# A change to a kernel

A Trainium2 kernel in raw Bass. Each change is traced through the code before it is run; then its result is given, and at the end why.

## The inputs

From the reference program:

~~~python
D_MODEL = 1024
BATCH = 1
SEQ = 128
DEPTH = 1
DEC_BATCH = 1
DEC_SEQ = 1024
PAST_LEN = 256
GRID_W = 64
MIX_WIDTH = D_MODEL
HG_WIDTH = MIX_WIDTH // 2
HG_HEAD_DIM = 128
HG_HEADS = HG_WIDTH // HG_HEAD_DIM
ATT_WIDTH = MIX_WIDTH - HG_WIDTH
HEAD_DIM = 64
N_HEADS = ATT_WIDTH // HEAD_DIM
N_KV_HEADS = 2
KV_WIDTH = N_KV_HEADS * HEAD_DIM
IN_WIDTH = 5 * HG_WIDTH + ATT_WIDTH + 2 * KV_WIDTH
D_FF = 128 * ((8 * D_MODEL // 3 + 127) // 128)
CHUNK = 16
Q_BLOCK = 128
ROPE_THETA = 10000.0
N_MOD = 9
ALPHA = (2.0 * DEPTH) ** 0.25
BETA = (8.0 * DEPTH) ** -0.25
LN_EPS = 1e-6
RMS_EPS = 1e-6
f32 = jnp.float32
kernel_name = "hymba_hgrn2_gqa_macaron_deepnorm_prefix_dit_step"
_drawn_inputs = setup_inputs
def setup_inputs(seed: int = 0) -> dict:
    key = jax.random.key(seed)
    ks = jax.random.split(key, 24)
    nrm = lambda k, shape, scale: scale * jax.random.normal(k, shape, f32)
    d = D_MODEL
    col_scale = jnp.ones((IN_WIDTH,), f32)
    col_scale = col_scale.at[HG_WIDTH:2 * HG_WIDTH].set(BETA).at[IN_WIDTH - KV_WIDTH:].set(BETA)
    return {
        "x_prompt": nrm(ks[0], (BATCH, SEQ, d), 1.0),
        "x_sample": nrm(ks[1], (DEC_BATCH, DEC_SEQ, d), 1.0),
        "cache_k": nrm(ks[2], (DEC_BATCH, DEPTH, PAST_LEN, N_KV_HEADS, HEAD_DIM), 1.0),
        "cache_v": nrm(ks[3], (DEC_BATCH, DEPTH, PAST_LEN, N_KV_HEADS, HEAD_DIM), 0.5),
        "state_hgrn_fwd": nrm(ks[4], (DEC_BATCH, DEPTH, HG_HEADS, HG_HEAD_DIM, HG_HEAD_DIM), 0.5),
        "state_hgrn_bwd": nrm(ks[5], (DEC_BATCH, DEPTH, HG_HEADS, HG_HEAD_DIM, HG_HEAD_DIM), 0.5),
        "c": nrm(ks[6], (DEC_BATCH, d), 1.0),
        "c_ctx": nrm(ks[7], (d,), 1.0),
        "w_mod": nrm(ks[8], (DEPTH, d, N_MOD * d), 0.5 * d ** -0.5),
        "b_mod": nrm(ks[9], (DEPTH, N_MOD * d), 0.02),
        "w_ffn1_in": nrm(ks[10], (DEPTH, d, 2 * D_FF), BETA * d ** -0.5),
        "w_ffn1_out": nrm(ks[11], (DEPTH, D_FF, d), BETA * D_FF ** -0.5),
        "w_ffn2_in": nrm(ks[12], (DEPTH, d, 2 * D_FF), BETA * d ** -0.5),
        "w_ffn2_out": nrm(ks[13], (DEPTH, D_FF, d), BETA * D_FF ** -0.5),
        "w_in": nrm(ks[14], (DEPTH, d, IN_WIDTH), d ** -0.5) * col_scale,
        "w_out": nrm(ks[15], (DEPTH, MIX_WIDTH, d), BETA * MIX_WIDTH ** -0.5),
        "q_norm_g": 1.0 + nrm(ks[16], (DEPTH, HEAD_DIM), 0.05),
        "k_norm_g": 1.0 + nrm(ks[17], (DEPTH, HEAD_DIM), 0.05),
        "hg_norm_g": 1.0 + nrm(ks[18], (DEPTH, HG_WIDTH), 0.05),
        "lb_logits_fwd": nrm(ks[19], (DEPTH + 1, HG_WIDTH), 0.5),
        "lb_logits_bwd": nrm(ks[20], (DEPTH + 1, HG_WIDTH), 0.5),
        "ln_g": 1.0 + nrm(ks[21], (DEPTH, 3, d), 0.05),
        "ln_b": nrm(ks[22], (DEPTH, 3, d), 0.02),
    }
def setup_inputs(seed=0):
    import zlib
    import numpy as np
    out = dict(_drawn_inputs(seed))
    spreads = {}
    factors = {'cache_k': 8.0,
     'cache_v': 8.0,
     'state_hgrn_fwd': 8.0,
     'state_hgrn_bwd': 8.0,
     'w_ffn1_in': 3.286,
     'w_ffn1_out': 3.288,
     'w_ffn2_in': 3.384,
     'w_ffn2_out': 3.376,
     'q_norm_g': 8.0,
     'hg_norm_g': 8.0}
    for name, (base, spread) in spreads.items():
        noise = np.random.default_rng([zlib.crc32(name.encode()), seed]).standard_normal(out[name].shape)
        drawn = base * np.exp(spread * noise) if base else spread * noise
        out[name] = __import__('jax').numpy.asarray(drawn.astype(out[name].dtype))
    for name, factor in factors.items():
        out[name] = (out[name] * factor).astype(out[name].dtype)
    return out
~~~

## The kernel

This version passes the check below. Parts that the changes do not touch are left out, as marked.

~~~python
from contextlib import ExitStack
import numpy as np
import concourse.bass as bass
from concourse import mybir
ALU = mybir.AluOpType
ACT = mybir.ActivationFunctionType
F32 = mybir.dt.float32
F16 = mybir.dt.float16
F32R = mybir.dt.float32r
I32 = mybir.dt.int32
AX_X = mybir.AxisListType.X
P = 128
D = 1024
KT = D // P
N_LAT, N_CTX = 1024, 128
TOK = N_LAT + N_CTX
NT = TOK // P
CTX_T = N_LAT // P
CH = 384
NCH = TOK // CH
TPC = CH // P
FF = 2816
NB = FF // P
GB = 2
NG = NB // GB
HGW = 512
HGH = 4
NH, NKV, DH = 8, 2, 64
QW, KVW = NH * DH, NKV * DH
IN_W = 5 * HGW + QW + 2 * KVW
PAST = 256
GRID_W = 64
N_MOD = 9
ALPHA = 2.0 ** 0.25
EPS = 1e-6
EXPONENT = 0x7F800000
FULL = 2.0 ** -14
TINY = 1e-30
SCAN = 32
NSC = TOK // SCAN
LSC = N_LAT // SCAN
C_BMOD, C_LNG, C_LNB, C_C, C_CCTX, C_LBF, C_LBB, C_HGN, C_END = 0, 72, 96, 120, 128, 136, 144, 152, 156
# ... lines 43 to 48 stand in the diff
        self.nc, self.at = nc, base
    def __call__(self, name, shape, dt=F32):
        size = int(np.prod(shape[1:])) * (2 if dt == F16 else 4)
        t = self.nc.alloc_sbuf_tensor_at(name, shape, dt, offset=self.at)
        self.at += (size + 31) // 32 * 32
        assert self.at <= self.nc.sbuf_usable_end, (name, self.at, self.nc.sbuf_usable_end)
        return t
class Chain:
    def __init__(self, eng, sem):
        self.eng, self.sem, self.n = eng, sem, 0
    def __call__(self, ins):
        self.n += 1
        ins.then_inc(self.sem, 1)
        self.eng.wait_ge(self.sem, self.n)
class LoopChain(Chain):
    def begin(self, i, per, before=0):
        self.per, self.n, self.base = per, 0, i * per + before
    def __call__(self, ins):
        self.n += 1
        ins.then_inc(self.sem, 1)
        self.eng.wait_ge(self.sem, self.base + self.n)
    def end(self):
        assert self.n == self.per, self.n
def power_of_two(nc, link, bound, q, s):
    link(nc.vector.tensor_scalar(q.bitcast(I32), bound.bitcast(I32), EXPONENT, None, ALU.bitwise_and))
    link(nc.vector.tensor_scalar(q, q, TINY, FULL, ALU.max, ALU.mult))
    link(nc.vector.reciprocal(s, q))
def spread_max(nc, K, out, column):
    return nc.tensor.matmul(out, column.broadcast_to([P, P]), K.ident[:], start=True, stop=True)
def largest(nc, out, x):
    return nc.vector.tensor_reduce(out, x, AX_X, ALU.max, apply_absolute_value=True)
class Feed:
    def __init__(self, K, ctx, nc, tag, src, tmp, banks, scale_i, shift_i, chunks=((0, 3), (3, 6), (6, 9))):
        self.K, self.nc, self.src, self.tmp, self.banks = K, nc, src, tmp, banks
        self.scale_i, self.shift_i, self.chunks = scale_i, shift_i, chunks
        sem = lambda n: K.semaphore(f"{tag}_{n}")
        self.turned, self.affine, self.hi, self.lo = sem("turned"), sem("affine"), sem("feed_hi"), sem("feed_lo")
    def turn_piece(self, pe, c, k):
        n, nb = c * KT + k, len(self.banks)
        if n >= nb:
            pe.wait_ge(self.affine, n - nb + 1)
        for j, t in enumerate(range(*self.chunks[c])):
            last = self.nc.tensor.transpose(self.banks[n % nb][:, j * P:(j + 1) * P],
                                            self.src[:, t, k * P:(k + 1) * P], self.K.ident[:])
        last.then_inc(self.turned, 1)
    def turn(self, pe, wait_chunk):
        for c in range(len(self.chunks)):
            wait_chunk(c)
            for k in range(KT):
                self.turn_piece(pe, c, k)
    def scale_pieces(self, act, c, *pieces):
        K, nc, nb = self.K, self.nc, len(self.banks)
        a0, wide = self.chunks[c][0] * P, (self.chunks[c][1] - self.chunks[c][0]) * P
        cuts = [(0, wide, 0)] if self.chunks[c][1] < NT else [(0, wide - P, 0), (wide - P, wide, 1)]
        for k in pieces:
            n = c * KT + k
            act.wait_ge(self.turned, n + 1)
            if n >= 2:
                act.wait_ge(self.lo, n - 1)
            for a, b, v in cuts:
                last = nc.scalar.activation(self.tmp[n % 2][:, a:b], self.banks[n % nb][:, a:b], ACT.Identity,
                                            bias=K.mod[:, self.shift_i * KT + k, v:v + 1],
                                            scale=K.mod[:, self.scale_i * KT + k, v:v + 1])
            last.then_inc(self.affine, 1)
            act.wait_ge(self.affine, n + 1)
            nc.scalar.activation(K.A[0][:, k, a0:a0 + wide], self.tmp[n % 2][:, 0:wide], ACT.Copy).then_inc(self.hi, 1)
    def scale(self, act, chunks=None):
        for c in range(len(self.chunks)) if chunks is None else chunks:
            self.scale_pieces(act, c, *range(KT))
    def rest_pieces(self, dve, c, *pieces):
        K, nc = self.K, self.nc
        a0, wide = self.chunks[c][0] * P, (self.chunks[c][1] - self.chunks[c][0]) * P
# ... lines 121 to 127 left out
class Modulation:
# ... lines 129 to 133 left out
    def __init__(self, K, nc, place, banks):
        self.K, self.nc = K, nc
        sem = lambda n: K.semaphore(f"mod_{n}")
# ... lines 137 to 202 left out
    def constants(self, gp):
        nc, K = self.nc, self.K
        link = Chain(gp, self.picked)
# ... lines 206 to 364 left out
class Projections:
    CHUNKS = ((0, 1), (1, 3), (3, 6), (6, 9))
    W, NP, NH10 = 256, 3, NH + NKV
    def __init__(self, K, nc, place, banks, ring_at, odd_at, out_at):
        self.K, self.nc = K, nc
        W, NP, NH10 = self.W, self.NP, self.NH10
        sem = lambda n: K.semaphore(f"qkv_{n}")
# ... lines 372 to 389 left out
        self.raw_in, self.w_max, self.w_spread, self.w_scale, self.w_hi, self.w_lo = (
            sem(n) for n in ("w_loaded", "w_max", "w_max_spread", "w_scaled", "w_hi", "w_lo"))
# ... lines 392 to 408 left out
    def load_residuals(self, sp):
        sp.wait_ge(self.w_lo, 1)
# ... lines 411 to 414 left out
    def store(self, sp, old_h_read):
# ... lines 416 to 423 left out
        sp.dma_start(K.new_v, K.V[:, CTX_T, :]).then_inc(self.cached, 16)
        sp.wait_ge(self.roped, NT)
        sp.dma_start(K.new_k, K.QK[:, CTX_T, QW:]).then_inc(self.cached, 16)
# ... lines 427 to 433 left out
    def tensor(self, pe, down_tile):
# ... lines 435 to 439 left out
        def project(t, *parts):
            pe.wait_ge(feed.lo, KT * (self.chunk(t) + 1))
            for m in parts:
                u = t * self.NP + m
                if t == 0:
                    pe.wait_ge(self.w_lo, m + 1)
# ... lines 446 to 542 left out
    def weights_lo(self, dve):
        for m in range(self.NP):
            dve.wait_ge(self.w_hi, m + 1)
            self.nc.vector.scalar_tensor_tensor(self.w[m][1][:], self.raw[m][:], self.ws[:, m:m + 1], self.w[m][0][:],
                                                ALU.mult, ALU.subtract).then_inc(self.w_lo, 1)
    def start(self, dve):
        self.link = Chain(dve, self.chain)
    def bracket(self, dve, t):
# ... lines 551 to 554 left out
        self.link(nc.vector.tensor_tensor(Y[:, t, :], Y[:, t, :], self.gate[:, int(t == CTX_T), :], ALU.mult))
        nc.vector.scalar_tensor_tensor(Y[:, t, :], self.xs[t % 2][:], ALPHA, Y[:, t, :], ALU.mult, ALU.add).then_inc(self.res_used, 1)
    def vector(self, dve, py, hq, y_ready, y_added, done):
        nc, K, Y, feed, link, NH10 = self.nc, self.K, self.K.Y, self.feed, self.link, self.NH10
        def gated(t):
            part, v = self.part[t % 2], int(t == CTX_T)
# ... lines 561 to 652 left out
    def pool(self, gp):
        nc = self.nc
        link = Chain(gp, self.pchain)
        link(nc.gpsimd.memset(self.half[:], -0.5))
        def norm_root(t):
            gp.wait_ge(self.bn, t + 1)
            link(nc.gpsimd.tensor_scalar(self.rs[:, t:t + 1], self.mv[:, t, 1:2], EPS, None, ALU.add))
            nc.gpsimd.tensor_tensor(self.rs[:, t:t + 1], self.rs[:, t:t + 1], self.half[:, 0:1], ALU.pow).then_inc(self.rstd, 1)
        def qk_root(t):
            gp.wait_ge(self.summed, t + 1)
# ... lines 663 to 674 left out
class MixOut:
    def __init__(self, K, nc, place, banks, w_at, row_at, feed_at, res_at):
        self.K, self.nc = K, nc
        sem = lambda n: K.semaphore(f"mixout_{n}")
# ... lines 679 to 692 left out
        self.py, self.o_spread_to = banks[4:7], banks[0][:, 0:P]
# ... lines 694 to 697 left out
        self.w_hi, self.w_lo, self.o_hi, self.o_lo, self.y_ready, self.y_taken = (
            sem(n) for n in ("w_hi", "w_lo", "o_hi", "o_lo", "y_ready", "y_taken"))
# ... lines 700 to 708 left out
    def load_late(self, sp):
        K = self.K
        sp.wait_ge(self.w_lo, KT)
# ... lines 712 to 717 left out
    def tensor(self, pe, win_spread):
# ... lines 719 to 736 left out
        for k in range(KT):
            pe.wait_ge(self.w_lo, k + 1)
# ... lines 739 to 775 left out
    def splits(self, dve):
# ... lines 777 to 780 left out
        def w_rest(k):
            dve.wait_ge(self.w_hi, k + 1)
            nc.vector.scalar_tensor_tensor(self.w[1][:, k, :], self.raw[k][:], self.ws[:, k:k + 1], self.w[0][:, k, :],
                                           ALU.mult, ALU.subtract).then_inc(self.w_lo, 1)
# ... lines 785 to 805 left out
    def gated(self, dve, t, *halves):
        for half in halves:
            u, cols = 2 * t + half, slice(half * 512, (half + 1) * 512)
            dve.wait_ge(self.y_ready, u + 1)
            self.nc.vector.scalar_tensor_tensor(self.K.Y[:, t, cols], self.py[u % 3], self.oq[:], self.gate[:, int(t == CTX_T), cols],
# ... lines 811 to 876 left out
    def pool(self, gp):
        nc, link = self.nc, Chain(gp, self.pchain)
        link(nc.gpsimd.memset(self.half[:], -0.5))
        for t in range(NT):
            gp.wait_ge(self.bn, t + 1)
            link(nc.gpsimd.tensor_scalar(self.rs[:, t:t + 1], self.mv[:, t, 1:2], EPS, None, ALU.add))
            nc.gpsimd.tensor_tensor(self.rs[:, t:t + 1], self.rs[:, t:t + 1], self.half[:], ALU.pow).then_inc(self.rstd, 1)
class Ending:
    def __init__(self, K, nc, tag, place, ln_i, gate_i, out_dst):
        self.K, self.nc, self.ln_i, self.gate_i, self.out_dst = K, nc, ln_i, gate_i, out_dst
        sem = lambda n: K.semaphore(f"{tag}_{n}")
# ... lines 888 to 912 left out
    def pool(self, gp):
        nc = self.nc
        link = Chain(gp, self.pchain)
        link(nc.gpsimd.memset(self.half[:], -0.5))
        for t in range(NT):
            gp.wait_ge(self.bn, t + 1)
# ... lines 919 to 943 left out
def ffn_phase(nc, K, place, banks, tag, w_in, w_out, unit_i, first=False, out_dst=None):
    with ExitStack() as ctx:
        sem = lambda n: K.semaphore(f"{tag}_{n}")
# ... lines 947 to 971 left out
        pa, pu, py = banks[0:2], banks[2:4], banks[4:7]
# ... lines 973 to 1083 left out
        def _(pe):
# ... lines 1085 to 1114 left out
            def down_tile(i, t, bank_free=None):
                pe.wait_ge(h_lo, i * UPG + GB * (t // TPC + 1))
                for half in range(2):
# ... lines 1118 to 1122 left out
                    for b in range(GB):
                        for a, w in PASSES:
                            last = nc.tensor.matmul(py[m % 3], h[a][:, b, t * P:(t + 1) * P],
                                                    wout[w][:, b, 0 if mod else int(t == CTX_T), half * 512:(half + 1) * 512],
# ... lines 1127 to 1573 left out
                late.rest_pieces(dve, 0, 6, 7)
                win_max(2, 0, 1)
                mix.affine(dve, 2)
                product(0, 0, 0, 1, n=2)
                mix.affine(dve, 3, 4)
                product(0, 0, 0, 2, n=3)
                win_scale(2, 0)
                win_lo(2, 0)
                wout_scale(0)
                product(0, 0, 1, 1, n=4)
                wout_lo(0)
                mix.affine(dve, 5)
                product(0, 0, 1, 2, n=5)
                hidden_max(0)
                win_max(3, 1, 1)
                link.at = link.n
                per = 26
                link.begin(1, per, link.at - per)
                group(1, 1, 1, rows=True)
                link.end()
                with dve.Fori(2, NG - 1, 2) as i:
                    link.begin(i, per, link.at - per)
                    group(i, 0, i)
                    link.end()
                    link.begin(i + 1, per, link.at - per)
                    group(i + 1, 1, i + 1)
                    link.end()
                link.begin(NG - 1, per, link.at - per)
                last_group(NG - 1)
            if mod:
                hidden_scale(NG - 1, last=True)
                hidden_lo(NG - 1, 0)
                qkv.vector(dve, py, hq[:], y_ready, y_added, (NG - 1) * HPG)
        @block.gpsimd
        def _(gp):
            if mod:
                mod.constants(gp)
                qkv.pool(gp)
            else:
                mix.pool(gp)
                end.pool(gp)
def attention_phase(nc, K, place, banks):
    HPK = NH // NKV
    with ExitStack() as ctx:
        sem = lambda n: K.semaphore(f"att_{n}")
        NKT = 2 + NT
        LATK = 2 + CTX_T
        SC = DH ** -0.5
        NPT = 6
        NU = NT * NKV
        ks = [place(f"k_stack_{kv}", [P, NKT * P], F32R) for kv in range(NKV)]
        vs = place("v_hi_lo", [P, NKT, NKV, 2, DH], F32R)
        qT = [[place(f"qT_{i}_{x}", [P, HPK * P], F32R) for x in ("hi", "lo")] for i in range(2)]
        spare = Plan(nc, K.o_at)
        pr = [[(spare if i == 0 and s < 3 else place)(f"probs_{i}_{s}", [P, LATK * P]) for s in range(HPK)] for i in range(2)]
        assert spare.at <= K.o_at + 4 * HGH * TOK
        pt = [[place(f"probsT_{i}_{x}", [P, HPK * P], F32R) for x in ("hi", "lo")] for i in range(NPT)]
        ck, cv = place("cache_k_rows", [P, 2, KVW]), place("cache_v_rows", [P, 2, KVW])
        low = place("score_min", [P, 2, HPK])
        rsum, rinv = place("prob_sums", [P, 2, HPK]), place("prob_sum_inverse", [P, 2, HPK])
        lowh, rrow, osum = (place(n, [DH, HPK * P]) for n in ("pv_low_half", "inverse_rows", "pv_sum"))
        kk = [place(f"k_twice_{kv}", [P, NKT, 2, DH]) for kv in range(NKV)]
        qq = [place(f"q_twice_{i}", [P, HPK, 2, DH]) for i in range(2)]
        S5 = K.score_banks
        T = [banks[5], banks[6]]
        OB = banks[7]
        cache_in, q_twice, v_hi, v_lo, turned, hi, lo, rows = (
            sem(n) for n in ("cache_in", "q_twice", "v_hi", "v_lo", "turned", "hi", "lo", "rows_copied"))
        k_twice = [sem(f"k_twice_{kv}") for kv in range(NKV)]
        s_main, s_tail, s_min, ex, inverse = (sem(n) for n in ("scores", "score_tails", "score_min", "exp", "inverse"))
        pv, low_out, added, scaled = sem("pv"), sem("low_copied"), sem("o_added"), sem("o_scaled")
        next_in, next_max = sem("scan_w_loaded"), sem("scan_w_max")
# ... lines 1646 to 1654 stand in the diff
        for u in range(NU):
            order += [("p", u, n) for n in range(min(9, tiles[u]))]
            if u + 2 < NU:
                order.append(("q", u + 2, 0))
            order += [("p", u, n) for n in range(9, tiles[u])]
            order.append(("r", u, 0))
        place_of = {x: i for i, x in enumerate(order)}
        split_at = {x: sum(y[0] != "r" for y in order[:i + 1]) for i, x in enumerate(order)}
        def score_view(u, s):
            if not full(u):
                return S5[:, 1536 * (s % 2):1536 * (s % 2) + P]
            return S5[:, 1280 * (s % 2):1280 * (s % 2) + LATK * P]
        @block.sync
        def _(sp):
            sp.dma_start(ck[:], K.cache_k.rearrange("(t p) h d -> p t (h d)", p=P)).then_inc(cache_in, 16)
            sp.dma_start(cv[:], K.cache_v.rearrange("(t p) h d -> p t (h d)", p=P)).then_inc(cache_in, 16)
            wv = K.w_mix[0].rearrange("(k p) n -> p k n", p=P)
            for b in range(5):
                sp.dma_start(K.scan_raw[:, b], wv[:, :, SCAN_COLS[b]:SCAN_COLS[b] + P]).then_inc(next_in, 16)
        @block.tensor
        def _(pe):
            def bank_of(*x):
                i = place_of[x]
                if i >= 2:
                    kind, u, n = order[i - 2]
                    if kind == "r":
                        pe.wait_ge(rows, u + 1)
                    else:
                        pe.wait_ge(lo, split_at[order[i - 2]])
                return T[i % 2]
            def turn_keys(kv, b):
                if b == 0:
                    pe.wait_ge(k_twice[kv], 2)
                bank = bank_of("k", kv, b)
                for j, kt in enumerate(range(*KB[b])):
                    last = nc.tensor.transpose(bank[:, j * P:(j + 1) * P], kk[kv][:, kt].rearrange("p x d -> p (x d)"), K.ident[:])
                last.then_inc(turned, 1)
            def turn_queries(u):
                if u >= NU:
                    return
                pe.wait_ge(q_twice, u + 1)
                bank = bank_of("q", u, 0)
                for j in range(HPK):
                    last = nc.tensor.transpose(bank[:, j * P:(j + 1) * P], qq[u % 2][:, j].rearrange("p x d -> p (x d)"), K.ident[:])
                last.then_inc(turned, 1)
            def scores(u, s, col, key, width):
                for x in range(2):
                    last = nc.tensor.matmul(S5[:, col:col + width], qT[u % 2][x][:, s * P:(s + 1) * P],
                                            ks[u % NKV][:, key:key + width], start=(x == 0), stop=(x == 1))
                return last
            def main(u, s):
                if not 0 <= u < NU:
                    return
                h = u * HPK + s
                pe.wait_ge(lo, split_at["q", u, 0])
                if h >= 2:
                    pe.wait_ge(ex, h - 1)
                if not full(u):
                    scores(u, s, 1536 * (s % 2), (NKT - 1) * P, P).then_inc(s_main, 1)
                elif s % 2 == 0:
                    scores(u, s, 0, 0, 512)
                    scores(u, s, 512, 512, 512).then_inc(s_main, 1)
                else:
                    scores(u, s, 1536, 256, 512)
                    scores(u, s, 2048, 768, 512).then_inc(s_main, 1)
            def tails(u, pair):
                if not 0 <= u < NU or not full(u):
                    return
                h = u * HPK + 2 * pair
                pe.wait_ge(lo, split_at["q", u, 0])
                if h:
                    pe.wait_ge(ex, h)
                scores(u, 2 * pair, 1024, 1024, 256)
                scores(u, 2 * pair + 1, 1280, 0, 256).then_inc(s_tail, 1)
# ... lines 1729 to 1737 left out
            def values(u, n):
# ... lines 1739 to 1744 left out
                v = vs[:, keys(u)[n], u % NKV].rearrange("p x d -> p (x d)")
# ... lines 1746 to 1802 left out
        def _(act):
            def keys_hi(kv, b):
                i = place_of["k", kv, b]
                c0, wd = KB[b][0] * P, (KB[b][1] - KB[b][0]) * P
                act.wait_ge(turned, i + 1)
                nc.scalar.activation(ks[kv][:, c0:c0 + wd], T[i % 2][:, 0:wd], ACT.Copy).then_inc(hi, 1)
# ... lines 1809 to 1829 left out
                                     scale=-1.0, accum_out=rsum[:, u % 2, s:s + 1]).then_inc(ex, 1)
            def low_half(u):
                act.wait_ge(pv, first[u + 1])
                if u:
                    act.wait_ge(added, u)
                nc.scalar.copy(lowh[:], OB[DH:P, :]).then_inc(low_out, 1)
            nc.scalar.activation(kk[1][:, 2:NKT], K.QK[:, :, QW + DH:QW + 2 * DH].unsqueeze(2).broadcast_to([P, NT, 2, DH]),
                                 ACT.Copy).then_inc(k_twice[1], 1)
            act.wait_ge(cache_in, 32)
            nc.scalar.activation(kk[1][:, 0:2], ck[:, :, DH:2 * DH].unsqueeze(2).broadcast_to([P, 2, 2, DH]), ACT.Copy).then_inc(k_twice[1], 1)
            def copy_rows(u):
                i = place_of["r", u, 0]
                act.wait_ge(turned, i + 1)
                if u:
                    act.wait_ge(scaled, 2 * u)
                nc.scalar.copy(rrow[:], T[i % 2][0:DH, :]).then_inc(rows, 1)
            for b in range(3):
                keys_hi(0, b)
            queries_hi(0)
            keys_hi(1, 0)
            exponents(0, 0)
            keys_hi(1, 1)
            exponents(0, 1)
            keys_hi(1, 2)
            queries_hi(1)
            exponents(0, 2)
            nc.scalar.activation(vs[:, 0:2, :, 0, :], cv[:].rearrange("p t (h d) -> p t h d", h=NKV), ACT.Copy).then_inc(v_hi, 1)
            nc.scalar.activation(vs[:, 2:NKT, :, 0, :], K.V[:].rearrange("p t (h d) -> p t h d", h=NKV), ACT.Copy).then_inc(v_hi, 1)
            exponents(0, 3)
            exponents(1, 0)
            for u in range(NU):
                probs_hi(u, 0)
                probs_hi(u, 1)
                probs_hi(u, 2)
                probs_hi(u, 3)
                exponents(u + 1, 1)
                probs_hi(u, 4)
                probs_hi(u, 5)
                probs_hi(u, 6)
                probs_hi(u, 7)
                exponents(u + 1, 2)
                probs_hi(u, 8)
                queries_hi(u + 2)
                exponents(u + 1, 3)
                probs_hi(u, 9)
                copy_rows(u)
                exponents(u + 2, 0)
                low_half(u)
        @block.vector
        def _(dve):
            def keys_lo(kv, b):
                i = place_of["k", kv, b]
                c0, wd = KB[b][0] * P, (KB[b][1] - KB[b][0]) * P
                dve.wait_ge(hi, split_at["k", kv, b])
                nc.vector.tensor_tensor(ks[kv][DH:P, c0:c0 + wd], T[i % 2][DH:P, 0:wd], ks[kv][DH:P, c0:c0 + wd].bitcast(F32),
                                        ALU.subtract).then_inc(lo, 1)
            def queries_lo(u):
                if u >= NU:
                    return
                i = place_of["q", u, 0]
                dve.wait_ge(hi, split_at["q", u, 0])
                nc.vector.scalar_tensor_tensor(qT[u % 2][1][:], T[i % 2], -SC, qT[u % 2][0][:].bitcast(F32),
                                               ALU.mult, ALU.subtract).then_inc(lo, 1)
            def probs_lo(u, n):
                if n >= tiles[u]:
                    return
                i, g = place_of["p", u, n], first[u] + n
                dve.wait_ge(hi, split_at["p", u, n])
                nc.vector.tensor_tensor(pt[g % NPT][1][:], T[i % 2], pt[g % NPT][0][:].bitcast(F32), ALU.subtract).then_inc(lo, 1)
            def least(u, s):
                if u >= NU:
                    return
# ... lines 1902 to 1908 stand in the diff
            def inverses(u):
                if u >= NU:
                    return
                dve.wait_ge(ex, (u + 1) * HPK)
                nc.vector.reciprocal(rinv[:, u % 2, :], rsum[:, u % 2, :]).then_inc(inverse, 1)
            def next_weight_max(b):
                dve.wait_ge(next_in, 16 * 5)
                largest(nc, K.scan_rmax[:, b:b + 1], K.scan_raw[:, b].rearrange("p k n -> p (k n)")).then_inc(next_max, 1)
            def add_halves(u):
                dve.wait_ge(low_out, u + 1)
                if u:
                    dve.wait_ge(scaled, 2 * u)
                nc.vector.tensor_tensor(osum[:], OB[0:DH, :], lowh[:], ALU.add).then_inc(added, 1)
            nc.vector.tensor_copy(kk[0][:, 2:NKT], K.QK[:, :, QW:QW + DH].unsqueeze(2).broadcast_to([P, NT, 2, DH])).then_inc(k_twice[0], 1)
            dve.wait_ge(cache_in, 32)
            nc.vector.tensor_copy(kk[0][:, 0:2], ck[:, :, 0:DH].unsqueeze(2).broadcast_to([P, 2, 2, DH])).then_inc(k_twice[0], 1)
            for b in range(3):
                keys_lo(0, b)
            queries_lo(0)
            keys_lo(1, 0)
            least(0, 0)
            keys_lo(1, 1)
            least(0, 1)
            keys_lo(1, 2)
            queries_lo(1)
            least(0, 2)
            least(0, 3)
            dve.wait_ge(v_hi, 2)
            nc.vector.tensor_tensor(vs[:, 0:2, :, 1, :], cv[:].rearrange("p t (h d) -> p t h d", h=NKV),
                                    vs[:, 0:2, :, 0, :].bitcast(F32), ALU.subtract).then_inc(v_lo, 1)
            nc.vector.tensor_tensor(vs[:, 2:NKT, :, 1, :], K.V[:].rearrange("p t (h d) -> p t h d", h=NKV),
                                    vs[:, 2:NKT, :, 0, :].bitcast(F32), ALU.subtract).then_inc(v_lo, 1)
            inverses(0)
            least(1, 0)
            for u in range(NU):
                probs_lo(u, 0)
                probs_lo(u, 1)
                least(u + 1, 1)
                probs_lo(u, 2)
                probs_lo(u, 3)
                probs_lo(u, 4)
                probs_lo(u, 5)
                least(u + 1, 2)
                probs_lo(u, 6)
                probs_lo(u, 7)
                least(u + 1, 3)
                queries_lo(u + 2)
                probs_lo(u, 8)
                least(u + 2, 0)
                inverses(u + 1)
                probs_lo(u, 9)
                add_halves(u)
                if NU - 7 <= u < NU - 2:
                    next_weight_max(u - NU + 7)
        @block.gpsimd
        def _(gp):
            def double(u):
                if u >= NU:
# ... lines 1967 to 1973 stand in the diff
            double(1)
            for u in range(NU):
                double(u + 2)
# ... lines 1977 to 1983 stand in the diff
                                            heads(osum), heads(rrow), ALU.mult).then_inc(scaled, 1)
                    gp.wait_ge(scaled, 2 * u + par + 1)
def view_chunks(x):
    return x[:].rearrange("p (c s) -> p c s", s=SCAN)
def hgrn_phase(nc, K, place, banks):
    with ExitStack() as ctx:
        sem = lambda n: K.semaphore(f"scan_{n}")
        raw, rmax = K.scan_raw, K.scan_rmax
        W = [[place(f"scan_w_{s}_{x}", [P, KT, P], F16) for x in ("hi", "lo")] for s in range(4)]
        wmax, wq = place("scan_w_max", [P, 5]), place("scan_w_unit", [P, 5])
        ws, winv = ([place(f"scan_w_{n}_{i}", [P, 5]) for i in range(2)] for n in ("scale", "inverse"))
        spread = place("scan_w_max_spread", [P, 5 * P])
        q, acc = place("scan_q", [P, TOK]), place("scan_out", [P, TOK])
        v = [place(f"scan_v_{i}", [P, NT, P]) for i in range(2)]
        vb = place("scan_v_blocks", [P, NT, P // SCAN, P])
        kT = place("ke_turned", [P, 4 * P])
        B = [[place(f"scan_buf_{d}_{i}", [P, TOK]) for i in range(4)] for d in range(2)]
        nb = place("scan_norm", [P, TOK])
        S = place("states", [P, NSC, P])
        am = [place(f"weights_{i}", [P, 4 * P]) for i in range(2)]
        reset = place("scan_reset", [P, CH])
        mask = [place(f"mask_{d}", [P, P]) for d in range(2)]
        ones = place("ones", [P, P])
        zero = place("zero_state", [P, P])
        eps = place("scan_eps", [P, 1])
        init = [place(f"init_state_{d}", [P, P]) for d in range(2)]
        fin = [place(f"final_state_{d}", [P, P]) for d in range(2)]
        sc = [place(f"chunk_sums_{d}", [P, 3, NSC]) for d in range(2)]
        lb = place("lower_bounds", [P, 3, 2, HGH])
        cur = place("head_cols", [P, 6])
        proj, tr, ub, ab, ob = banks[0:3], banks[3], banks[4:6], banks[6], banks[7]
        (raw_in, w_hi, w_lo, acc_p, left, lbs, ready, head) = (
            sem(n) for n in ("w_loaded", "w_hi", "w_lo", "projected", "left_psum", "lb_ready", "consts_ready", "head_cols"))
        (logf, sums, sums_e, dev, e_dev, factors) = (
            sem(n) for n in ("logf", "sums", "sums_exp", "deviation", "deviation_exp", "factors"))
        (kt_s, kb_s, vb_s, a_s, am_s, u_s, st_s, o_s, oe_s) = (
            sem(n) for n in ("ke_turned", "ke_copied", "v_blocks", "weights", "weights_masked", "updates", "states", "out", "out_taken"))
        init_in, fin_s, sq_s, rs_s = (sem(n) for n in ("init_loaded", "final_ready", "squares", "rstd"))
        stored, chain, pchain = sem("states_stored"), sem("chain"), sem("pool_chain")
        mix_in = [sem(f"mixout_w_loaded_{i}") for i in range(3)]
        mix_parts = ((0, 2, 3), (1, 4), (5, 6, 7))
        first_max, w_turned = K.wide[3][:, 0:5 * P], sem("first_w_max_spread")
        w_max, w_stored, w_spread, w_scale = sem("w_max"), sem("w_max_stored"), sem("w_max_loaded"), sem("w_scaled")
        wv = K.w_mix[0].rearrange("(k p) n -> p k n", p=P)
        V_, G_, F0, Q_, F1 = range(5)
        NBLK = 5
        COLS = SCAN_COLS
        COUNT = [NT, NCH, NCH, NCH, NCH]
        SLOT = [0, 1, 2, 3, 1]
        rounds = [[[0, 1, 2, 3], [4, 5, 6, 7], [8]], [[7, 6, 5, 4], [3, 2, 1, 0], [8]]]
        RPH, TPH = 6, 2 * NT
        CPT = P // SCAN
        ring = [(0, b, i) for b in range(NBLK) for i in range(COUNT[b])]
        for h in range(HGH):
            n = h + 1
            parts = [[(n, V_, i) for i in range(3)], [(h - 1, "norm", i) for i in range(NCH)], [(n, V_, i) for i in range(3, NT)],
                     [(n, b, i) for b in (G_, F0, Q_, F1) for i in range(NCH)]]
            ring += [x for part in parts for x in part if (x[1] == "norm" and h) or (x[1] != "norm" and n < HGH)]
        ring += [(HGH - 1, "norm", i) for i in range(NCH)]
        ring_at = {x: i for i, x in enumerate(ring)}
        split_at = [(0, V_), (0, G_), (0, F0), (0, Q_), (0, F1), (1, V_), (1, F0), (1, Q_)]
        for n in range(1, HGH):
            split_at += [(n, G_), (n, F1)] + ([(n + 1, V_), (n + 1, F0), (n + 1, Q_)] if n + 1 < HGH else [])
        split_at = {x: i for i, x in enumerate(split_at)}
        def before(d, c):
            if c == (0, LSC - 1)[d]:
                return init[d][:]
            if c == (LSC, NSC - 1)[d]:
                return zero[:]
            return S[:, c, :]
        def after(d, c):
            if c == (LSC - 1, 0)[d]:
# ... lines 2056 to 2060 left out
        @block.sync
        def _(sp):
            def initial(h):
                for d, src in enumerate((K.state_f, K.state_b)):
                    sp.dma_start(init[d][:], src[bass.ds(h, 1)].rearrange("o k v -> (o k) v")).then_inc(init_in, 16)
            def final(h):
                sp.wait_ge(fin_s, 2 * h + 2)
                for d, dst in enumerate((K.new_f, K.new_b)):
                    sp.dma_start(dst[bass.ds(h, 1)].rearrange("o k v -> (o k) v"), fin[d][:]).then_inc(stored, 16)
            def load(n, b):
                sp.wait_ge(w_lo, split_at[n - 1, b] + 1)
                sp.dma_start(raw[:, b], wv[:, :, COLS[b] + n * P:COLS[b] + (n + 1) * P]).then_inc(raw_in, 16)
            def spread_max(n, late):
                done = 2 * (n - 1) + late
                a, b = (4, 5) if late else (0, 4)
                sp.wait_ge(w_max, done + 1)
                if done:
                    sp.wait_ge(w_spread, 16 * done)
                flat = K.spread[a:b, :].rearrange("j p -> (j p)")
                sp.dma_start(flat.rearrange("(p j) -> p j", j=b - a), rmax[:, a:b]).then_inc(w_stored, 16)
                sp.wait_ge(w_stored, 16 * (done + 1))
                sp.dma_start(spread[:, a * P:b * P], flat.unsqueeze(0).broadcast_to([P, (b - a) * P])).then_inc(w_spread, 16)
            initial(0)
            load(1, V_)
            load(1, G_)
            load(1, F0)
            load(1, Q_)
            spread_max(1, 0)
            load(1, F1)
            spread_max(1, 1)
            def mix_weights(k, part):
                sp.dma_start(K.mix_raw[k][:], K.w_mix_out[0][k * P:(k + 1) * P, :]).then_inc(mix_in[part], 16)
            for h in range(HGH):
                if h == HGH - 2:
                    for part in (0, 1):
                        for b in mix_parts[part]:
                            sp.wait_ge(w_lo, split_at[HGH - 1, b] + 1)
                            mix_weights(b, part)
                if h == HGH - 1:
                    sp.wait_ge(acc_p, ring_at[HGH - 1, F1, NCH - 1] + 1)
                    for k in mix_parts[2]:
                        mix_weights(k, 2)
                if h + 2 < HGH:
                    load(h + 2, V_)
                    load(h + 2, F0)
                    load(h + 2, Q_)
                    load(h + 2, G_)
                    spread_max(h + 2, 0)
                    load(h + 2, F1)
                final(h)
                if h + 1 < HGH:
                    sp.wait_ge(o_s, (h + 1) * RPH + 2)
                    initial(h + 1)
                if h + 2 < HGH:
                    spread_max(h + 2, 1)
            sp.wait_ge(stored, HGH * 32 + 32)
        @block.gpsimd
        def _(gp):
            link = Chain(gp, pchain)
            link(nc.gpsimd.memset(zero[:], 0.0))
            link(nc.gpsimd.memset(ones[:], 1.0))
            link(nc.gpsimd.memset(eps[:], EPS))
            link(nc.gpsimd.memset(reset[:], 1.0))
            link(nc.gpsimd.memset(view_chunks(reset)[:, :, 0:1], 0.0))
            for d in range(2):
                m3 = view_chunks(mask[d])
                link(nc.gpsimd.memset(mask[d][:], 1.0))
                link(nc.gpsimd.affine_select(out=m3, in_=m3, compare_op=ALU.is_ge, fill=0.0, base=0,
                                             pattern=[[-SCAN, CPT], [0, SCAN]], channel_multiplier=1))
                link(nc.gpsimd.affine_select(out=m3, in_=m3, compare_op=ALU.is_ge, fill=0.0, base=SCAN - 1,
                                             pattern=[[SCAN, CPT], [0, SCAN]], channel_multiplier=-1))
                s = (1, -1)[d]
# ... lines 2133 to 2138 stand in the diff
                if h:
                    gp.wait_ge(u_s, h * TPH + 1)
                for t0, t1 in ((0, 4), (4, NT)):
                    for c in range(CPT):
                        rows = slice(c * SCAN, (c + 1) * SCAN)
                        last = nc.gpsimd.tensor_copy(vb[rows, t0:t1, c, :], v[h % 2][rows, t0:t1, :])
                    last.then_inc(vb_s, 1)
        @block.tensor
        def _(pe):
            for b in range(NBLK):
                last = nc.tensor.matmul(first_max[:, b * P:(b + 1) * P], rmax[:, b:b + 1].broadcast_to([P, P]), K.ident[:],
                                        start=True, stop=True)
            last.then_inc(w_turned, 1)
            pe.wait_ge(ready, 1)
            def project(n, b, *units):
                if n >= HGH:
                    return
                for i in units:
                    u = ring_at[n, b, i]
                    if i == 0:
                        pe.wait_ge(w_lo, split_at[n, b] + 1)
                    pe.wait_ge(left, u + 1)
                    w, m = W[SLOT[b]], 0
                    for k in range(KT):
                        for x, y in PASSES:
                            if b == V_:
                                last = nc.tensor.matmul(proj[u % 3][:, 0:P], K.A[x][:, k, i * P:(i + 1) * P], w[y][:, k, :],
                                                        start=(m == 0), stop=(m == 3 * KT - 1))
                            else:
                                last = nc.tensor.matmul(proj[u % 3][:, 0:CH], w[x][:, k, :], K.A[y][:, k, i * CH:(i + 1) * CH],
                                                        start=(m == 0), stop=(m == 3 * KT - 1))
                            m += 1
                    last.then_inc(acc_p, 1)
            def square_sums(h):
                if h < 0:
                    return
                pe.wait_ge(sq_s, h + 1)
                for c in range(NCH):
                    if h == HGH - 1 and c == NCH - 1:
                        pe.wait_ge(sq_s, h + 2)
                    u = ring_at[h, "norm", c]
                    pe.wait_ge(left, u + 1)
                    nc.tensor.matmul(proj[u % 3][:, 0:CH], ones[:], nb[:, c * CH:(c + 1) * CH], start=True, stop=True).then_inc(acc_p, 1)
            def turn(h, d, r):
                R = h * RPH + 3 * d + r
                if r == 0:
                    pe.wait_ge(factors, h * 2 + d + 1)
                pe.wait_ge(kb_s, R + 1)
                for j, t in enumerate(rounds[d][r]):
                    last = nc.tensor.transpose(tr[:, j * P:(j + 1) * P], B[d][0][:, t * P:(t + 1) * P], K.ident[:])
                last.then_inc(kt_s, 1)
            def weights(h, d, r):
                _, Bq, Bi, Bd = B[d]
                pe.wait_ge(am_s, h * RPH + 3 * d + r + 1)
                for j, t in enumerate(rounds[d][r]):
                    last = nc.tensor.matmul(ab[:, j * P:(j + 1) * P], Bd[:, t * P:(t + 1) * P], Bq[:, t * P:(t + 1) * P],
                                            start=True, stop=True)
                last.then_inc(a_s, 1)
            def updates(h, d, r, *js):
                pe.wait_ge(kb_s, h * RPH + 3 * d + r + 2)
                for j in js:
                    t = rounds[d][r][j]
                    p = NT * d + 4 * r + j
                    pe.wait_ge(st_s, h * TPH + p + 1)
                    if d == 0 and (t == 0 or t == 4):
                        pe.wait_ge(vb_s, h * 2 + t // 4 + 1)
                    nc.tensor.matmul(ub[p % 2][:, 0:CPT * P], kT[:, j * P:(j + 1) * P], vb[:, t].rearrange("p c v -> p (c v)"),
                                     start=True, stop=True).then_inc(u_s, 1)
            def outputs(h, d, r):
                _, Bq, Bi, Bd = B[d]
                tiles = rounds[d][r]
                R = h * RPH + 3 * d + r
# ... lines 2211 to 2401 left out
        def _(dve):
# ... lines 2403 to 2407 left out
            def split(n, b):
# ... lines 2409 to 2411 left out
                nc.vector.scalar_tensor_tensor(W[SLOT[b]][1][:], raw[:, b], ws[n % 2][:, b:b + 1], W[SLOT[b]][0][:],
                                               ALU.mult, ALU.subtract).then_inc(w_lo, 1)
# ... lines 2414 to 2620 left out
def program(nc, K):
# ... lines 2622 to 2643 left out
    with ExitStack() as ctx:
# ... lines 2645 to 2651 left out
        K.x_rows = lambda t: K.x_sample[0, t * P:(t + 1) * P, :] if t < CTX_T else K.x_prompt[0]
        K.x1_rows = lambda t: x1[t * P:(t + 1) * P, :]
        y_rows = lambda t: K.y_sample[0, t * P:(t + 1) * P, :] if t < CTX_T else K.y_prompt[0]
# ... lines 2655 to 2665 left out
_OUTS = {"y_prompt": (1, N_CTX, D), "y_sample": (1, N_LAT, D), "new_k": (1, 1, N_CTX, NKV, DH),
         "new_v": (1, 1, N_CTX, NKV, DH), "new_f": (1, 1, HGH, P, P), "new_b": (1, 1, HGH, P, P)}
# ... lines 2668 to 2690 left out
~~~

## The check

Each version is built for the chip and then run in the instruction-level simulator with its race detector on. The run must end, and the outputs must be finite and agree with the reference within bounds. A version can fail by a data race, a semaphore race, a deadlock, NaN or inf, wrong values, a read of memory that it has not written, or a refusal by the build. The simulator fills memory that was never written with NaN and refuses most reads of bytes that still belong to an earlier tile.

## Change 1, to the kernel above

~~~diff
--- before.py
+++ after.py
@@ -43,6 +43,7 @@
 PASSES = ((0, 0), (0, 1), (1, 0))
 SCAN_RAW_AT = 208864
 SCAN_COLS = (HGW, 4 * HGW, 2 * HGW, 0, 3 * HGW)
+QUERY_TILES = (0, 1, 2, 3, 4, 5, 6, CTX_T, 7)
 OPEN_ORDER = ((0, 0), (1, 0), (0, 1), (0, 2), (1, 1), (1, 2))
 class Plan:
     def __init__(self, nc, base):
@@ -1646,9 +1647,11 @@
         block = ctx.enter_context(nc.Block())
         KB = [(0, 4), (4, 8), (8, NKT)]
         def keys(u):
-            return range(LATK) if u < NKV * CTX_T else range(NKT - 1, NKT)
+            return range(LATK) if full(u) else range(NKT - 1, NKT)
+        def tile_of(u):
+            return QUERY_TILES[u // NKV]
         def full(u):
-            return u < NKV * CTX_T
+            return tile_of(u) != CTX_T
         tiles = [len(keys(u)) for u in range(NU)]
         first = [sum(tiles[:u]) for u in range(NU + 1)]
         order = [("k", 0, 0), ("k", 0, 1), ("k", 0, 2), ("q", 0, 0), ("k", 1, 0), ("k", 1, 1), ("k", 1, 2), ("q", 1, 0)]
@@ -1902,7 +1905,7 @@
                 h = u * HPK + s
                 dve.wait_ge(s_main, h + 1)
                 if full(u):
-                    dve.wait_ge(s_tail, 2 * u + s // 2 + 1)
+                    dve.wait_ge(s_tail, 2 * sum(full(x) for x in range(u)) + s // 2 + 1)
                 if s % 2:
                     dve.wait_ge(ex, h)
                 nc.vector.tensor_reduce(low[:, u % 2, s:s + 1], score_view(u, s), AX_X, ALU.min).then_inc(s_min, 1)
@@ -1967,7 +1970,7 @@
                     return
                 if u >= 2:
                     gp.wait_ge(turned, place_of["q", u - 2, 0] + 1)
-                t, kv = u // NKV, u % NKV
+                t, kv = tile_of(u), u % NKV
                 q = K.QK[:, t, kv * HPK * DH:(kv + 1) * HPK * DH].rearrange("p (j d) -> p j d", d=DH)
                 nc.gpsimd.tensor_copy(qq[u % 2][:], q.unsqueeze(2).broadcast_to([P, HPK, 2, DH])).then_inc(q_twice, 1)
             double(0)
@@ -1977,7 +1980,7 @@
                 gp.wait_ge(added, u + 1)
                 gp.wait_ge(rows, u + 1)
                 gp.wait_ge(q_twice, min(u + 3, NU))
-                kt0, t = HGH + 2 * (u % NKV), u // NKV
+                kt0, t = HGH + 2 * (u % NKV), tile_of(u)
                 for par in range(2):
                     heads = lambda x: x[:].rearrange("p (a b q) -> p a b q", b=2, q=P)[:, :, par, :]
                     nc.gpsimd.tensor_tensor(K.O[par * DH:(par + 1) * DH, kt0:kt0 + 2, t * P:(t + 1) * P],
@@ -2133,6 +2136,7 @@
                 link(nc.gpsimd.affine_select(out=mask[d][:], in_=mask[d][:], compare_op=ALU.is_ge, fill=0.0, base=0,
                                              pattern=[[s, P]], channel_multiplier=-s))
             gp.sem_inc(ready, 1)
+            gp.wait_ge(w_lo, 4)
             link(nc.gpsimd.memset(vb[:], 0.0))
             for h in range(HGH):
                 gp.wait_ge(left, ring_at[h, V_, NT - 1] + 4)
~~~

### Trace

1. The hunks, in order.
 - Module constant `QUERY_TILES = (0, 1, 2, 3, 4, 5, 6, CTX_T, 7)`: the query tile of each pair of units.
 - `keys`, `tile_of`, `full`: feed `tiles`, `first`, `order`, `place_of`, `split_at`, hence the waits on `turned`, `hi`, `lo`, `pv`.
 - `least`: the threshold on `s_tail`.
 - `double`: the tile read from `K.QK` into `qq`.
 - Pool tail: the tile column written in `K.O`.
 - `hgrn_phase`, Pool: `gp.wait_ge(w_lo, 4)` before `memset(vb)`.

2. Names and coverage. `CTX_T` = 8 is defined above the tuple. `keys` calls `full`, which calls `tile_of`; both exist before `tiles = [len(keys(u)) ...]` runs. The nine entries are a permutation of 0..8, and NU = 18, so `u // NKV` runs 0..8. Units 0..13 are full on tiles 0..6, units 14 and 15 are the context tile, and units 16 and 17 are full on tile 7. `tiles` is fourteen times 10, then 1, 1, 10, 10. Context queries see key tile 10 only, and `ks` puts context there because NKT = 11. This closes.

3. `s_tail`. `tails` returns for a non-full unit; each call on a full unit gives one increment, two per unit. Before unit 16 there are 14 full units, so 28 increments. `least(16, 0)` waits for 28 + 0 + 1 = 29, `least(16, 2)` for 30, `least(17, 2)` for 32. The total is 32. The former formula would ask 33 at unit 16; the new one gives the same value as before for u up to 13. This closes on `if not 0 <= u < NU or not full(u): return`.

4. Order of turns around the short units. The end of unit 13 is p(13,8), q15, p(13,9), r13. Then p(14,0), q16, r14, p(15,0), q17, r15, p(16,0), p(16,1), and so on. The two T banks alternate by index. The reuse waits are: p(14,0) on lo of p(13,9); q16 on rows >= 14; r14 on lo of p(14,0); p(15,0) on lo of q16; q17 on rows >= 15; r15 on lo of p(15,0); p(16,0) on lo of q17; p(16,1) on rows >= 16. `copy_rows(u)` gives rows u + 1. Each needed event comes from work whose turn is earlier in the order.

5. Do hi and lo increments arrive in the order that `split_at` counts? ACT in iteration 14 does `probs_hi(14,0)`, then `queries_hi(16)`, matching. DVE does `probs_lo(14,0)`, then `queries_lo(16)`, matching. In a full iteration DVE puts `queries_lo(u+2)` ahead of `probs_lo(u,8)`, while the order puts p8 first. With split L for p8, the q subtraction gives L and p8 gives L + 1, so a PE wait of L for p(u,9) alone would not prove p8 read. The PE sequence that might put `main(u+2,0)`, with its wait of L + 1, before that turn is left out. The swap exists for units 0..13 in this version, a subset of the former 0..15. Units 14 and 15 have no p8; units 16 and 17 have no q, so their order is p8, p9 with counts in step. The change adds no such case.

6. Score banks at the step from short to full. Short heads use column 0 (bank 0) or 1536 (bank 3). Head 64 is (16,0): `main` waits ex >= 63, so head 62, the last user of bank 0, has been read by ACT, and by DVE because ACT follows `s_min` only if the omitted exponent wait says so; that wait is unchanged and its lines are left out. Head 63 sits in bank 3 and is not touched by banks 0 and 1. `tails(16,0)` writes bank 2 after ex >= 64. `main(16,1)` writes banks 3 and 4 after ex >= 64. Could DVE and ACT meet in bank 2? `least` on odd heads waits `ex >= h`, so the even head's exponent is over. For head 64 the preceding exponent is over through the `tails` wait. The Trainium skill on PSUM makes any two engines in one bank and quadrant an error; no new pair appears here.

7. Is there a cycle in iteration 14? DVE: probs_lo(14,0), least(15,1..3), queries_lo(16), least(16,0), inverses(15), add_halves(14), next_weight_max(3). ACT: probs_hi(14,0), exponents(15,1), (15,2), queries_hi(16), exponents(15,3), copy_rows(14), exponents(16,0), low_half(14). `least(16,0)` needs `tails(16,0)`, which needs ex = 64 from exponents(15,3), which needs least(15,3), earlier on DVE. `exponents(16,0)` needs least(16,0), ahead of add_halves(14), and low_half(14) follows. No printed edge points backwards. Whether PE issues `main(16,0)` and `tails(16,0)` before values that wait for `added` is in the omitted lines; its helpers take u and n and the full case makes the same demand.

8. Two-deep buffers. `inverses(15)` overwrites `rinv[:, 1]`, read by the turn of r13. DVE has passed the hi wait of p(14,0), turned after r13, so it closes. `exponents(16,0)` writes `pr[0][0]` after ACT's `probs_hi(14,0)`, the sole turn of unit 14; it writes `rsum[:, 0]` after least(16,0), queued behind inverses(14). `qq[0]` for unit 16 waits for the turn of q14. `pt` slots follow `first[u] + n`: unit 14 uses 140, unit 15 uses 141, unit 16 uses 142..151, mod 6, contiguous with the counts.

9. The last units are now full. For u = 16 and 17, `queries_*`, `double`, `least(u+2)` and `inverses(18)` return; `exponents` and the PE tail are partly omitted. ACT and DVE still call p0..p9, then `copy_rows`, `low_half`, `add_halves`. r17 waits for lo of p(17,8), a real increment. The PE epilogue for a ten-tile final unit is left out; the printed `low_half` asks pv = `first[18]` = 162.

10. Data identity. `double(u)` reads `K.QK` at `tile_of(u)`, and the Pool tail writes `K.O` columns at `tile_of(u)`. Units 14 and 15 write columns 1024..1151, units 16 and 17 write 896..1023. Both sides use the same map, so every column is written once. The blocks are 4..7 of O; spare probabilities stay within the first `4 * HGH * TOK` bytes. Values cannot land in the wrong token.

11. `gp.wait_ge(w_lo, 4)`. The first five splits in `split_at` are (0,V), (0,G), (0,F0), (0,Q), (0,F1), in slots 0, 1, 2, 3, 1. Four of them use distinct slots, so none needs a projection to free its weights. Could they need Pool? Pool's constants and `gp.sem_inc(ready, 1)` come before the wait, so PE and the others are released. The only printed Pool products after it are `vb` and `vb_s`, used in `updates`, after projections. Increments of `w_lo` come from the DVE split, one per split, and nothing printed clears it; the threshold is a plain lower bound. `vb` is still zeroed under `link` before the copies, so no unwritten read arises. The delay is harmless.

12. Forecast. The riskiest new access is the full head 64 after short heads: its scores are complete only with the tail, and the new `s_tail` count of 29 plus PE's `wait_ge(ex, h)` closes it. No printed line fails. The residual risk is an omitted PE or ACT line that assumes the context units are last. A pass is expected.

Verdict before the run: it passes the check (chance of passing: 86 in 100).

### Result

The version passed the check. It also gave the right result on a Trainium2 chip.

## Why change 1 passed

A near version deadlocked:

~~~text
DeadlockException: Deadlock detected!
simulate(): machine quiescent with 7 timeline(s) still parked — deadlock:
  Core 0: DVE waits for PE, PE waits for DVE.
  The program has branches, so an instruction said to be still to come may never run.
  Core 0: DVE is stuck at I-13280 (TensorReduce, kernel.py:1911): att_score_tails (Sem196) is 29 and must be >= 33. PE I-11617 (Matmult, kernel.py:1705) would add 1, but comes 12 instructions after I-11603, where PE is stuck; 2 more instructions would add to it.
[cut]
~~~

From that version to this one:

~~~diff
--- before.py
+++ after.py
@@ -1906,5 +1906,5 @@
                 dve.wait_ge(s_main, h + 1)
                 if full(u):
-                    dve.wait_ge(s_tail, 2 * u + s // 2 + 1)
+                    dve.wait_ge(s_tail, 2 * sum(full(x) for x in range(u)) + s // 2 + 1)
                 if s % 2:
                     dve.wait_ge(ex, h)
~~~

`QUERY_TILES` puts the context tile at units 14 and 15, ahead of the full units 16 and 17. `tails` returns for a unit that is not full, so `s_tail` rises by two per full unit only: 28 before unit 16 and 32 in all.

The weak place is the threshold in `least`. The old `2 * u + s // 2 + 1` equals the count only while every earlier unit is full. With the context last, no later full unit met the gap. Now `least(16, 0)` would ask for 33, more than the kernel ever adds.

The near version shows this: DVE is stuck at I-13280 with `att_score_tails` at 29 and "must be >= 33". The message has I-11617 adding 1 and two more instructions adding to it, which gives 32, still short. PE is parked at I-11603 and waits for DVE. Which semaphore PE waits on is not printed.

The line `2 * sum(full(x) for x in range(u)) + s // 2 + 1` asks for 28 + 0 + 1 = 29, exactly the value reached. `least(17, 2)` asks for 30 + 1 + 1 = 32, the total. The deciding rule comes from the code: a threshold must count the increments actually issued. The message confirms it. The other maps agree, since `double` and the `K.O` write both use `tile_of(u)`.

The trace in hindsight. The forecast was right. Step 3 decided it: it counted 28 tail increments before unit 16, a new threshold of 29, a former one of 33 and a total of 32. The near run shows the same 29 and 33. Steps 5, 6, 7 and 9 leaned in part on left-out PE and ACT lines: the early `queries_lo`, the exponent wait, the placing of `main(16, 0)`, and the ten-tile final unit. The pass settles for the simulator that none of them fails, and the chip run separately gave the right result. It does not show which left-out line orders the bank reuse raised in step 5.

To carry over. When units that skip an increment are moved ahead of units that wait on that semaphore, recompute each later threshold from the increments actually issued, and compare the largest threshold with the total.
